# A change to a kernel

A Trainium2 kernel in Tile. Each change is traced through the code before it is run; then its result is given, and at the end why.

## The inputs

From the reference program:

~~~python
D_MODEL = 2048
BATCH = 1
SEQ = 256
DEPTH = 1
CTX_LEN = 256
GRID_W = 64
ATTN_HEADS = 8
ATTN_HEAD_DIM = 64
ATTN_VALUE_DIM = 2 * ATTN_HEAD_DIM
ATTN_WIDTH = ATTN_HEADS * ATTN_VALUE_DIM
QK_WIDTH = 2 * ATTN_HEADS * ATTN_HEAD_DIM
ROPE_THETA = 10000.0
Q_BLOCK = 128
POOL_WINDOWS = (2, 4, 8, 16)
POOL_GROUPS = len(POOL_WINDOWS)
POOL_WIDTH = D_MODEL // 2
POOL_GROUP_DIM = POOL_WIDTH // POOL_GROUPS
N_BRANCHES = 2
D_FF = 4 * D_MODEL
EPS = 1e-6
Q_OFF = 0
K_OFF = Q_OFF + QK_WIDTH
V_OFF = K_OFF + QK_WIDTH
P_OFF = V_OFF + ATTN_WIDTH
G_OFF = P_OFF + POOL_WIDTH
IN_WIDTH = G_OFF + N_BRANCHES * D_MODEL
kernel_name = "hybrid_diffattn_pool_dit_layer"
_drawn_inputs = setup_inputs
def setup_inputs(seed: int = 0) -> dict:
    key = jax.random.key(seed)
    ks = jax.random.split(key, 24)
    f32 = jnp.float32
    def nrm(k, shape, scale):
        return jax.random.normal(k, shape, f32) * scale
    return {
        "x": nrm(ks[0], (BATCH, SEQ, D_MODEL), 1.0),
        "c": nrm(ks[1], (BATCH, D_MODEL), 1.0),
        "ctx": nrm(ks[2], (BATCH, CTX_LEN, D_MODEL), 1.0),
        "c_ctx": nrm(ks[3], (D_MODEL,), 1.0),
        "w_mod": nrm(ks[4], (DEPTH, D_MODEL, 6 * D_MODEL), D_MODEL ** -0.5),
        "b_mod": nrm(ks[5], (DEPTH, 6 * D_MODEL), 0.02),
        "norm_attn_w": 1.0 + nrm(ks[6], (DEPTH, D_MODEL), 0.1),
        "w_in": nrm(ks[7], (DEPTH, D_MODEL, IN_WIDTH), D_MODEL ** -0.5),
        "q_norm_w": 1.0 + nrm(ks[8], (DEPTH, ATTN_HEAD_DIM), 0.1),
        "k_norm_w": 1.0 + nrm(ks[9], (DEPTH, ATTN_HEAD_DIM), 0.1),
        "lambda_q1": nrm(ks[10], (DEPTH, ATTN_HEAD_DIM), 0.1),
        "lambda_k1": nrm(ks[11], (DEPTH, ATTN_HEAD_DIM), 0.1),
        "lambda_q2": nrm(ks[12], (DEPTH, ATTN_HEAD_DIM), 0.1),
        "lambda_k2": nrm(ks[13], (DEPTH, ATTN_HEAD_DIM), 0.1),
        "subln_w": 1.0 + nrm(ks[14], (DEPTH, ATTN_VALUE_DIM), 0.1),
        "pool_w": nrm(ks[15], (DEPTH, POOL_GROUPS, POOL_GROUP_DIM, POOL_GROUP_DIM), POOL_GROUP_DIM ** -0.5),
        "pool_scale": 1.0 + nrm(ks[16], (DEPTH, POOL_WIDTH), 0.1),
        "w_a_up": nrm(ks[17], (DEPTH, ATTN_WIDTH, D_MODEL), ATTN_WIDTH ** -0.5),
        "w_b_up": nrm(ks[18], (DEPTH, POOL_WIDTH, D_MODEL), POOL_WIDTH ** -0.5),
        "w_o": nrm(ks[19], (DEPTH, D_MODEL, D_MODEL), D_MODEL ** -0.5),
        "norm_mlp_w": 1.0 + nrm(ks[20], (DEPTH, D_MODEL), 0.1),
        "w_ff1": nrm(ks[21], (DEPTH, D_MODEL, D_FF), D_MODEL ** -0.5),
        "w_ff2": nrm(ks[22], (DEPTH, D_FF, D_MODEL), D_FF ** -0.5),
    }
def setup_inputs(seed=0):
    import zlib
    import numpy as np
    out = dict(_drawn_inputs(seed))
    spreads = {}
    factors = {'q_norm_w': 4.508,
     'k_norm_w': 3.719,
     'lambda_q1': 200.0,
     'lambda_q2': 158.096,
     'lambda_k2': 8.0}
    for name, (base, spread) in spreads.items():
        noise = np.random.default_rng([zlib.crc32(name.encode()), seed]).standard_normal(out[name].shape)
        drawn = base * np.exp(spread * noise) if base else spread * noise
        out[name] = __import__('jax').numpy.asarray(drawn.astype(out[name].dtype))
    for name, factor in factors.items():
        out[name] = (out[name] * factor).astype(out[name].dtype)
    return out
~~~

## The kernel

This version passes the check below.

~~~python
import math
from functools import partial
from contextlib import ExitStack
import numpy as np
import concourse.bass as bass
import concourse.tile as tile
from concourse import mybir
from concourse._compat import with_exitstack
F32 = mybir.dt.float32
F32R = mybir.dt.float32r
AF = mybir.ActivationFunctionType
ALU = mybir.AluOpType
AX = mybir.AxisListType
P = 128
D = 2048
KT = D // P
T = 256
NH = 8
EPS = 1e-6
LAM0 = 0.8 - 0.6 * math.exp(0.0)
SQ_MAX = 3.39e38
SUM_MAX = 3.385e38
EVERY = 4.4
WINDOWS = (2, 4, 8, 16)
PRM = {}
_o = 0
for _n, _w in (("ident", 128), ("c", 16), ("cc", 16), ("bca", 16), ("bsa", 16), ("nw", 16),
               ("pscale", 8), ("subln", 1), ("edge", 60), ("quads", 2)):
    PRM[_n] = (_o, _o + _w)
    _o += _w
PRM_W = _o
PRQ = {}
_o = 0
for _n, _w in (("cos", 128), ("sin", 128), ("wq", 64), ("wk", 64), ("lq1", 64), ("lk1", 64),
               ("lq2", 64), ("lk2", 64)):
    PRQ[_n] = (_o, _o + _w)
    _o += _w
PRQ_W = _o
@with_exitstack
def layer(ctx: ExitStack, tc, a, out):
    nc = tc.nc
    pool = ctx.enter_context(tc.tile_pool(name="sb", bufs=1))
    psum = ctx.enter_context(tc.tile_pool(name="ps", bufs=8, space=bass.MemoryType.PSUM))
    pe, gp = nc.tensor, nc.gpsimd
    pin = tc.keep_in_program_order
    ordered = [False]
    ordered_pe = [False]
    class Engine:
        def __init__(self, engine, flag):
            self.engine = engine
            self.flag = flag
        def __getattr__(self, name):
            emit = getattr(self.engine, name)
            return (lambda *a, **k: pin(emit(*a, **k))) if self.flag[0] else emit
    act, vec, pe, sp = Engine(nc.scalar, ordered), Engine(nc.vector, ordered), Engine(nc.tensor, ordered_pe), nc.sync
    def bank(name):
        return psum.tile([P, 512], F32, tag="ps", name=name)
    def work(name, shape=None, dt=F32):
        return pool.tile(shape or [P, 512], dt, tag="w2", name=name, bufs=9)
    def s16(name, shape, dt=F32):
        return pool.tile(shape, dt, tag="s16", name=name, bufs=7)
    def s8(name, shape, dt=F32):
        return pool.tile(shape, dt, tag="s8", name=name, bufs=2)
    def small(name, n):
        return pool.tile([P, 16], F32, tag="sm", name=name, bufs=12)[:, 0:n]
    def pairtile(name):
        return s16(name, [P, 2, 8, T], F32R)
    late = [None]
    credit = [0.0]
    credit_rate = [0.0]
    waiting = []
    def later(n, fn):
        waiting.append([n, fn])
    def tick():
        for w in waiting:
            w[0] -= 1
        while waiting:
            due = [w for w in waiting if w[0] <= 0]
            if not due:
                break
            waiting.remove(due[0])
            due[0][1]()
    def flush():
        while waiting:
            waiting.pop(0)[1]()
    def raw_chunk(src, n=1024):
        raw = pool.tile([P, n], F32, tag="raw", name="raw", bufs=5)
        sp.dma_start(raw, src)
        return raw
    def chain(*gens):
        for g in gens:
            yield from g
    stream = []
    def plan(name, *idx, rate=0.0):
        stream.append(((name,) + idx, rate))
    for f in range(KT):
        for i in range(4):
            plan("w_m", f, i)
            if f in (2, 3) and i % 2 == 1:
                plan("cT", 2 * f - 4 + i // 2)
            if (f, i) == (9, 0):
                plan("prq")
        j = 2 if f == 6 else -1 if f == 5 or f % 2 == 0 else f // 2
        if j >= 0:
            plan("w_k", 0, j)
            plan("w_q", 0, j)
    for n, g, rate in (("w_v", 0, 1.5), ("w_q", 1, 1.0), ("w_k", 1, 1.5), ("w_v", 1, 1.5)):
        for ch in range(8):
            plan(n, g, ch, rate=rate)
    for g in range(4):
        for i in range(4):
            plan("w_p", 2 * g + i // 2, i % 2, rate=1.0)
            if g > 1 and i == 1:
                plan("pool_w", g - 2)
    for g in range(4):
        for n, nk in (("w_gb_in", 8), ("w_b", 4), ("w_ga_in", 8), ("w_a", 4)):
            for ch in range(nk):
                plan(n, g, ch, rate=0.42)
                if g == 0 and n == "w_gb_in" and ch in (1, 7):
                    plan("pool_w", 2 if ch == 1 else 3)
    for g in range(4):
        for ch in range(8):
            plan("w_o", g, ch, rate=0.25 if g < 3 else 0.0)
            if g == 0:
                plan("x", ch // 4, ch % 4)
    for b in range(9):
        if b == 0:
            for k in range(KT):
                plan("w_ff1a", k, rate=0.25 if k > 3 else 0.0)
        elif b < 8:
            for i in range(16):
                plan("w_ff1", 8 * b - 8 + i // 2, i % 2, rate=0.25)
        for g in range(4 if b > 0 else 0):
            for ch in range(4):
                plan("w_ff2", b - 1, g, ch, rate=0.25)
    AHEAD = 2
    FIRST_AHEAD = 3
    x1s = []
    first = []
    def x1_tile():
        if not x1s:
            x1s.append(s16("x1", [P, 2, D]))
        return x1s[0]
    loaded = []
    done = [0]
    wide = [None]
    def mod_raw(f, i):
        if f % 2 == 0:
            return pool.tile([P, 1024], F32, tag="raw", name="raw", bufs=5)
        if i > 1:
            return pool.tile([P, 1024], F32, tag="aT", name="raw", bufs=2)
        if i == 0:
            wide[0] = s8("raw", [P, 2, 1024])
        return wide[0][:, i, :]
    def load_next():
        key, rate = stream[len(loaded)]
        src = a[key[0]]
        for i in key[1:]:
            src = src[i]
        if key[0] == "prq":
            nc.sync.dma_start(prq, src)
            loaded.append((key, None, None))
            return
        if key[0] in ("cT", "x"):
            dst = cT[:, 4 * key[1]:4 * key[1] + 4, :] if key[0] == "cT" else x1_tile()[:, key[1], key[2] * 512:key[2] * 512 + 512]
            nc.sync.dma_start(dst, src)
            loaded.append((key, None, None))
            return
        n = src.shape[-1]
        if key[0] == "w_m":
            raw = mod_raw(*key[1:])
            sp.dma_start(raw, src)
            loaded.append((key, raw, raw))
            return
        raw = raw_chunk(src, n)
        if key[:2] == ("w_k", 0):
            if not first:
                first.append(s16("first", [P, 4, 1024], F32R))
            i = 2 * (key[2] % 2)
            hi, lo = first[0][:, i, :], first[0][:, i + 1, :]
        else:
            hi = pool.tile([P, n], F32R, tag="whi", name="whi", bufs=3)
            lo = pool.tile([P, n], F32R, tag="wlo", name="wlo", bufs=3)
        act.copy(hi, raw)
        vec.tensor_sub(lo, raw, hi.bitcast(F32))
        loaded.append((key, hi, lo))
        credit[0] += rate
        credit_rate[0] = rate
        while credit[0] >= 1.0:
            credit[0] -= 1.0
            if late[0] is not None:
                next(late[0], None)
    def wchunk(*key, ahead=AHEAD):
        while len(loaded) < min(done[0] + 1 + ahead, len(stream)) or loaded[done[0]][1] is None:
            if loaded and done[0] < len(loaded) and loaded[done[0]][1] is None:
                done[0] += 1
                continue
            load_next()
        got, hi, lo = loaded[done[0]]
        assert got == key, (got, key)
        loaded[done[0]] = None
        done[0] += 1
        tick()
        return hi, lo
    def split(hi, lo, src):
        act.copy(hi, src)
        vec.tensor_sub(lo, src, hi.bitcast(F32))
    def mm3(o, l_hi, l_lo, r_hi, r_lo, start, stop):
        pe.matmul(o, l_hi, r_hi, start=start, stop=False)
        pe.matmul(o, l_hi, r_lo, start=False, stop=False)
        pe.matmul(o, l_lo, r_hi, start=False, stop=stop)
    def rsq(v, n, div, tag=None):
        mk = (lambda nm: small(nm, n)) if n <= 16 else (lambda nm: work(nm, [P, n]))
        y = mk(tag or "rq_y")
        pin(act.activation(y, v, AF.Ln, scale=div * 2.0 ** -64, bias=epsb))
        act.activation(y, y, AF.Exp, scale=-0.5, bias=ebias)
        t = mk("rq_t")
        vec.scalar_tensor_tensor(t, y, -0.5 * div, y, ALU.mult, ALU.mult)
        vec.scalar_tensor_tensor(t, v, EPS / div, t, ALU.add, ALU.mult)
        vec.scalar_tensor_tensor(y, t, 1.5, y, ALU.add, ALU.mult)
        return y
    prm = pool.tile([P, PRM_W], F32, tag="prm", name="prm")
    prq = s8("prq", [P, PRQ_W])
    nc.sync.dma_start(prm, a["prm"])
    xT = s16("xT", [P, KT, T])
    cT = s16("cT", [P, KT, T])
    for i in range(4):
        nc.sync.dma_start(xT[:, 4 * i:4 * i + 4, :], a["xT"][i])
    def pr(name):
        lo, hi = PRM[name]
        return prm[:, lo:hi]
    def pq(name):
        lo, hi = PRQ[name]
        return prq[:, lo:hi]
    ident = pr("ident")
    ones = pool.tile([P, P], F32R, tag="ones", name="ones")
    vec.memset(ones.bitcast(F32), 1.0)
    ebias = pool.tile([P, 1], F32, tag="ebias", name="ebias")
    vec.memset(ebias, -32.0 * math.log(2.0))
    epsb = pool.tile([P, 1], F32, tag="epsb", name="epsb")
    vec.memset(epsb, EPS * 2.0 ** -64)
    mean = pool.tile([P, P], F32, tag="mean", name="mean")
    vec.memset(mean, 1.0 / P)
    sg = work("sg", [P, 32])
    act.activation(sg, prm[:, PRM["c"][0]:PRM["cc"][1]], AF.Sigmoid)
    tc.keep_in_program_order(act.preload_act_table_set("natural_log_exp_and_others"))
    sil = pool.tile([P, 2, KT], F32, tag="sil", name="sil")
    vec.tensor_mul(sil.rearrange("p a k -> p (a k)"), sg, prm[:, PRM["c"][0]:PRM["cc"][1]])
    cv = work("cv", [P, KT, 32])
    vec.memset(cv, 0.0)
    vec.tensor_copy(cv[:, :, 0:2], sil.rearrange("p a k -> p k a"))
    quads = pr("quads")
    vec.tensor_scalar(pr("bca"), pr("bca"), 1.0, None, ALU.add)
    bias2 = prm[:, PRM["bca"][0]:PRM["bsa"][1]].rearrange("p (a k) -> p a k", a=2)
    tabs = pool.tile([P, 4, 2, 64], F32, tag="tabs", name="tabs")
    wkt = pool.tile([P, 64], F32, tag="wkt", name="wkt")
    nlam = pool.tile([P, 1], F32, tag="nlam", name="nlam")
    sub8 = pool.tile([P, 1], F32, tag="sub8", name="sub8")
    vec.tensor_scalar(sub8, pr("subln"), 1.0 - LAM0, None, ALU.mult)
    def tables():
        vec.tensor_copy(wkt, pq("wk"))
        vec.tensor_scalar(pq("wq"), pq("wq"), 0.125, None, ALU.mult)
        for i, w in enumerate(("wq", "wk")):
            wv = pq(w)
            for t in range(2):
                vec.tensor_mul(tabs[:, 2 * i, t, :], pq("cos")[:, t * 64:t * 64 + 64], wv)
                so = tabs[:, 2 * i + 1, t, :].rearrange("p (a b f) -> p a b f", a=2, b=2)
                si = pq("sin")[:, t * 64:t * 64 + 64].rearrange("p (a b f) -> p a b f", a=2, b=2)
                wr = wv.rearrange("p (a b f) -> p a b f", a=2, b=2)
                for b in range(2):
                    vec.tensor_mul(so[:, :, b, :], si[:, :, b, :], wr[:, :, 1 - b, :])
        lm = work("lm", [P, 2, 64])
        lam2 = small("lam2", 2)
        for i in range(2):
            vec.tensor_mul(lm[:, i, :], pq(f"lq{i + 1}"), pq(f"lk{i + 1}"))
        vec.reduce_sum(lam2, lm, axis=AX.X)
        act.activation(lam2, lam2, AF.Exp)
        vec.tensor_sub(nlam, lam2[:, 1:2], lam2[:, 0:1])
        vec.tensor_scalar(nlam, nlam, -LAM0, None, ALU.add)
    hL = [pairtile(f"hL{i}") for i in range(2)]
    hC = [pairtile(f"hC{i}") for i in range(2)]
    def act_slice(tiles, k, part):
        return tiles[k // 8][:, part, k % 8, :]
    def both(tiles, k):
        return tiles[k // 8][:, :, k % 8, :]
    def tok(tiles, k, part, t):
        return tiles[k // 8][:, part, k % 8, t * P:t * P + P]
    def mod_tile(f, ps):
        raws = [wchunk("w_m", f, i, ahead=FIRST_AHEAD)[0] for i in range(4)]
        c = (f % 2) * T
        for i in range(4):
            for j in range(4):
                k = 4 * i + j
                pe.matmul(ps[32 * j:32 * j + 32, c:c + T], cv[:, k, :], raws[i][:, j * T:j * T + T],
                          start=k < 4, stop=k >= 12)
        rows = work("rows", [P, T])
        act.copy(rows, ps[:, c:c + T])
        return rows
    def mod_columns(f, rows):
        pt = bank("modT")
        for a in range(2):
            pe.matmul(pt[:, 2 * a:2 * a + 2], rows[:, a * P:a * P + P], quads, start=a == 0, stop=a == 1,
                      skip_group_check=True)
        col = small("col", 4)
        act.copy(col, pt[:, 0:4])
        c3 = col.rearrange("p (a c) -> p a c", a=2)
        vec.tensor_add(c3, c3, bias2[:, :, f:f + 1].broadcast_to([P, 2, 2]))
        vec.tensor_scalar(c3[:, 0, :], c3[:, 0, :], pr("nw")[:, f:f + 1], None, ALU.mult)
        return c3
    def hidden(f, t, c3):
        src, h = ((xT, hL), (cT, hC))[t]
        u = work("hw", [P, T])
        ht, k8 = h[f // 8], f % 8
        bias = c3[:, 1, t:t + 1]
        vec.scalar_tensor_tensor(u, src[:, f, :], c3[:, 0, t:t + 1], rms[t], ALU.mult, ALU.mult)
        act.activation(ht[:, 0, k8, :], u, AF.Identity, bias=bias)
        vec.scalar_tensor_tensor(ht[:, 1, k8, :], u, bias, ht[:, 0, k8, :].bitcast(F32), ALU.add, ALU.subtract)
    def tokens(nt):
        return [(hL, 0), (hL, 1), (hC, 0), (hC, 1)][:nt]
    def xmm(banks, toks, k, hi, lo, sl, first, last):
        for ps, (h, t) in zip(banks, toks):
            mm3(ps, tok(h, k, 0, t), tok(h, k, 1, t), hi[:, sl], lo[:, sl], first, last)
    def xstat(w, banks, toks, nk=8, last=1):
        for ch in range(nk - last + 1):
            n = last if ch == nk - last else 1
            chunks = [wchunk(*w, ch + i, ahead=AHEAD - i) for i in range(n)]
            order = [(i, kk, t) for i in range(n) for kk in range(2) for t in range(len(banks))]
            if ch == nk - last:
                order.sort(key=lambda o: o[2])
            groups = [order] if n == 1 else [[o for o in order if o[2] == t] for t in range(len(banks))]
            for group in groups:
                for part in range(2):
                    for i, kk, t in group:
                        k = 2 * (ch + i) + kk
                        h, tt = toks[t]
                        wt = chunks[i][part][:, kk * 512:kk * 512 + 512]
                        if part == 0:
                            pe.matmul(banks[t], tok(h, k, 0, tt), wt, start=k == 0, stop=False)
                            pe.matmul(banks[t], tok(h, k, 1, tt), wt, start=False, stop=False)
                        else:
                            pe.matmul(banks[t], tok(h, k, 0, tt), wt, start=False, stop=k == 2 * nk - 1)
            yield len(banks)
    turned = [0, 0]
    def qk_evac(ps, tt, g, dest, tab, wait):
        raw = work("qraw")
        act.copy(raw, ps)
        sq = work("qsq")
        act.activation(sq, ps, AF.Square)
        ss = small("qss", 8)
        vec.reduce_sum(ss, sq.rearrange("p (h d) -> p h d", d=64), axis=AX.X)
        r = rsq(ss, 8, 1.0 / 64)
        r3 = raw.rearrange("p (h d) -> p h d", d=64)
        vec.tensor_mul(r3, r3, r.unsqueeze(2).broadcast_to([P, 8, 64]))
        if tt < 2:
            sq3 = sq.rearrange("p (h d) -> p h d", d=64)
            for ax in range(2):
                for b in range(2):
                    o = ax * 32 + b * 16
                    i = ax * 32 + (1 - b) * 16
                    vec.tensor_mul(sq3[:, :, o:o + 16], r3[:, :, i:i + 16],
                                   tabs[:, tab + 1, tt, o:o + 16].unsqueeze(1).broadcast_to([P, 8, 16]))
            vec.tensor_mul(r3, r3, tabs[:, tab, tt, :].unsqueeze(1).broadcast_to([P, 8, 64]))
            gp.tensor_add(raw, raw, sq)
        else:
            vec.tensor_mul(r3, r3, wkt.unsqueeze(1).broadcast_to([P, 8, 64]))
        def turn():
            pt = bank("qkT")
            for i in range(4):
                pin(pe.transpose(pt[:, i * P:i * P + P], raw[:, i * P:i * P + P], ident))
            act.copy(dest[:, 4 * g:4 * g + 4, tt * P:tt * P + P], pt.rearrange("p (i t) -> p i t", t=P))
            turned[g] += 1
        later(wait, turn)
    def square_sums(src, eng, sb, i):
        sq = [work("sq") for _ in range(2)]
        for h in range(2):
            k = 4 * i + 2 * h
            xs = src[:, k:k + 2, :].rearrange("p a t -> p (a t)")
            act.activation(sq[h], xs, AF.Square)
        eng.tensor_add(sq[0], sq[0], sq[1])
        return lambda: [pin(pe.matmul(sb[:, 0:T], mean, sq[0][:, h * T:h * T + T], start=(i + h == 0), stop=(i + h == 4)))
                        for h in range(2)]
    fb = {}
    held = {}
    def pair_steps(n, j):
        w = "w_q" if n == "q" else "w_k"
        if w not in fb:
            fb[w] = [bank(f"{w}_{t}") for t in range(4 if n != "q" else 2)]
        hi, lo = held[w, j]
        for kk in range(2):
            k = 2 * j + kk
            for t in range(2):
                t4 = t + (2 if n == "kc" else 0)
                xmm([fb[w][t4]], [tokens(4)[t4]], k, hi, lo, slice(kk * 512, kk * 512 + 512), k == 0, k == KT - 1)
                yield
    def steps(n):
        for _ in range(n):
            next(side, None)
    order = [("kx", 0), ("q", 0), ("kx", 1), ("q", 1), ("kc", 0), ("kc", 1), ("kx", 2), ("q", 2), ("kc", 2)]
    for j in range(3, 7):
        order += [("kx", j), ("q", j), ("kc", j)]
    side = chain(*(pair_steps(*o) for o in order))
    PACE = (0, 0, 4, 4, 6, 6, 8, 8) + (6,) * 8
    cols = {}
    total = []
    def context_squares(i):
        sq = [work("sq") for _ in range(2)]
        for h in range(2):
            act.activation(sq[h], cT[:, 4 * i + 2 * h:4 * i + 2 * h + 2, :].rearrange("p a t -> p (a t)"), AF.Square)
        vec.tensor_add(sq[0], sq[0], sq[1])
        if total:
            vec.tensor_add(total[0], total[0], sq[0])
        else:
            total.append(sq[0])
    context = {4: (0, 1), 5: (2, 3, 4), 6: (5, 6)}
    ordered_pe[0] = True
    sb = bank("ssq")
    for i in range(4):
        square_sums(xT, vec, sb, i)()
    rms = [rsq(sb[:, 0:T], T, P / D, "rms")]
    for f in range(KT):
        if f % 2 == 0:
            ps = bank("mod")
        rows = mod_tile(f, ps)
        if f == 4:
            sq = total[0]
            vec.tensor_add(sq[:, 0:T], sq[:, 0:T], sq[:, T:2 * T])
            sb = bank("ssq")
            pe.matmul(sb[:, 0:T], mean, sq[:, 0:T], start=True, stop=True)
            rms.append(rsq(sb[:, 0:T], T, P / D, "rms"))
        j = 2 if f == 6 else -1 if f == 5 or f % 2 == 0 else f // 2
        if j >= 0:
            for w in ("w_k", "w_q"):
                held[w, j] = wchunk(w, 0, j, ahead=FIRST_AHEAD if j < 7 else 1)
        steps(PACE[f] // 2)
        cols[f] = mod_columns(f, rows)
        steps(PACE[f] - PACE[f] // 2)
        hidden(f, 0, cols[f])
        for k in context.get(f, (f,) if f > 6 else ()):
            hidden(k, 1, cols[k])
        if f in (2, 3):
            for i in range(2):
                context_squares(2 * f - 4 + i)
        if f == 10:
            tables()
    lasts = [pair_steps(n, 7) for n in ("kx", "q", "kc")]
    for _ in range(2):
        for g in lasts:
            next(g)
            next(g)
    ordered_pe[0] = False
    kb, qb = fb["w_k"], fb["w_q"]
    qT = s8("qT", [P, NH, T])
    kT = s16("kT", [P, NH, 2 * T])
    for t in range(4):
        qk_evac(kb[t], t, 0, kT, 2, 3 + t)
    for t in range(2):
        qk_evac(qb[t], t, 0, qT, 0, 6 + t)
    ga_bc = s8("ga_bc", [P, D])
    mods = {}
    parts = []
    def late_gen():
        for name in ("ga", "cm", "sm", "gm"):
            if name == "ga":
                dst = ga_bc
            elif name == "gm":
                mods["gm"] = s8("gm_bc", [P, D])
                dst = mods["gm"]
            else:
                if "sb" not in mods:
                    mods["sb"] = s16("sb", [P, 2, D])
                dst = mods["sb"][:, 0 if name == "cm" else 1, :]
            for half in range(2):
                yield
                for part in parts:
                    if part in waiting:
                        waiting.remove(part)
                        part[1]()
                acc = pool.tile([P, 1024], F32, tag="macc", name="macc", bufs=1)
                gp.memset(acc, 0.0)
                nc.gpsimd.dma_start(acc[0:1, :], a["b_" + name][half])
                norm_w = []
                for k in range(KT):
                    raw = raw_chunk(a["w_" + name][half, k])
                    if name == "cm" and k == 8:
                        for q in range(2):
                            norm_w.append(work("nmw"))
                            nc.gpsimd.dma_start(norm_w[q], a["nmw"][2 * half + q])
                    later(2 if credit_rate[0] < 1 else 1, partial(late_part, acc, raw, k))
                    parts.append(waiting[-1])
                    if k == KT - 1:
                        o = dst[:, half * 1024:half * 1024 + 1024]
                        later(2 if credit_rate[0] < 1 else 1, partial(late_split, acc, norm_w, o))
                        parts.append(waiting[-1])
                    yield
    def late_part(acc, raw, k):
        pin(vec.scalar_tensor_tensor(acc, raw, sil[:, 0, k:k + 1], acc, ALU.mult, ALU.add))
    def late_split(acc, norm_w, o):
        for q in range(2):
            part = partial(late_half, q, acc, norm_w, o)
            if q == 0:
                part()
            else:
                later(2, part)
                parts.append(waiting[-1])
    def late_half(q, acc, norm_w, o):
        ah, al = work("ah", dt=F32R), work("al", dt=F32R)
        split(ah, al, acc[:, q * 512:q * 512 + 512])
        later(3, partial(late_sum, ah, al, norm_w[q] if norm_w else None, o[:, q * 512:q * 512 + 512]))
    def late_sum(ah, al, wr, o):
        ps = bank("late")
        pin(pe.matmul(ps, ones, ah, start=True, stop=False))
        pe.matmul(ps, ones, al, start=False, stop=True)
        if wr is not None:
            vec.scalar_tensor_tensor(o, ps, 1.0, wr, ALU.add, ALU.mult)
        else:
            act.copy(o, ps)
    late[0] = late_gen()
    v = s16("v", [P, 4, 1024])
    values = [0]
    def v_group(g):
        bs = [bank(f"v{g}_{t}") for t in range(4)]
        for ch, w in enumerate(xstat(("w_v", g), bs, tokens(4))):
            yield w if g == 0 or ch > 1 else 2 * ch
        for t in range(4):
            act.copy(v[:, t, g * 512:g * 512 + 512], bs[t])
        values[0] += 4
    def k_group(g):
        bs = [bank(f"k{g}_{t}") for t in range(4)]
        for ch, w in enumerate(xstat(("w_k", g), bs, tokens(4))):
            if ch < 7:
                yield w
        for t in range(4):
            qk_evac(bs[t], t, g, kT, 2, 3 + t)
        yield w
    def q_group(g):
        bs = [bank(f"q{g}_{t}") for t in range(2)]
        for _ in xstat(("w_q", g), bs, tokens(2)):
            yield 0
        for t in range(2):
            qk_evac(bs[t], t, g, qT, 0, 4 + t)
    oT = pairtile("oT")
    heads = [0]
    aTs = {}
    ob = {}
    def scores(h, qt):
        pp, mx, sm = [], small("mx", 2), small("sm2", 2)
        bs = []
        for p in range(2):
            ps = bank("sc")
            sl = slice(64 * p, 64 * p + 64)
            pe.matmul(ps, qT[sl, h, qt * P:qt * P + P], kT[sl, h, :], start=True, stop=True)
            vec.reduce_max(mx[:, p:p + 1], ps, axis=AX.X, negate=True)
            bs.append(ps)
        for p in range(2):
            e = work("e")
            act.activation(e, bs[p], AF.Exp, bias=mx[:, p:p + 1], accum_out=sm[:, p:p + 1])
            pp.append(e)
        r = small("rs", 2)
        vec.reciprocal(r, sm)
        vec.tensor_mul(r[:, 1:2], r[:, 1:2], nlam)
        act.activation(pp[1], pp[1], AF.Copy, scale=r[:, 1:2])
        vec.scalar_tensor_tensor(pp[0], pp[0], r[:, 0:1], pp[1], ALU.mult, ALU.add)
        return pp[0]
    def a_transpose(h, qt, at):
        if qt == 0:
            aTs[h] = pool.tile([P, 4, T], F32, tag="aT", name="aT", bufs=2)
        pt = bank("aTp")
        for i in range(4):
            pin(pe.transpose(pt[:, i * P:i * P + P], at[:, i * P:i * P + P], ident))
        act.copy(aTs[h][:, :, qt * P:qt * P + P], pt.rearrange("p (i t) -> p i t", t=P))
    def av(h):
        assert h < values[0]
        if h % 2 == 0:
            ob[h // 2] = bank("ob")
        ps = ob[h // 2]
        for kc in range(4):
            pe.matmul(ps[:, (h % 2) * T:(h % 2) * T + T], v[:, kc, h * P:h * P + P], aTs[h][:, kc, :],
                      start=(kc == 0), stop=(kc == 3))
        if h % 2 == 1:
            osb = work("osb")
            act.copy(osb, ps)
            sq = work("osq")
            act.activation(sq, ps, AF.Square)
            gp.tensor_scalar(sq, sq, SQ_MAX, None, ALU.min)
            def norm():
                sp = bank("osum")
                pin(pe.matmul(sp, mean, sq, start=True, stop=True))
                r = rsq(sp, 512, 1.0)
                vec.scalar_tensor_tensor(r, sp, SUM_MAX / P, r, ALU.is_lt, ALU.mult)
                vec.scalar_tensor_tensor(osb, osb, sub8, r, ALU.mult, ALU.mult)
                o2 = osb.rearrange("p (a t) -> p a t", t=T)
                split(oT[:, 0, h - 1:h + 1, :], oT[:, 1, h - 1:h + 1, :], o2)
                heads[0] += 2
            later(5, norm)
    def attention(h0, h1):
        units = [(h, qt) for h in range(h0, h1) for qt in range(2)]
        behind = []
        for u in units + [None, None]:
            while u and turned[u[0] // 4] < 6 or len(behind) == 2 and behind[0][1] == 1 and values[0] < behind[0][0]:
                yield
            if u:
                behind.append((*u, scores(*u)))
            if len(behind) > 2 or not u:
                h, qt, at = behind.pop(0)
                a_transpose(h, qt, at)
                if qt == 1 and h > h0:
                    av(h - 1)
            yield
        av(h1 - 1)
        yield
    ybh = [None]
    diff = []
    def pooling():
        yb = pairtile("yb")
        ybh[0] = yb
        diff.clear()
        for g, w in enumerate(WINDOWS):
            ps = bank("pin")
            for i in range(2):
                for kc in range(2):
                    hi, lo = wchunk("w_p", 2 * g + i, kc)
                    for kk in range(8):
                        k = 8 * kc + kk
                        sl = slice(kk * P, kk * P + P)
                        mm3(ps[:, i * T:i * T + T], hi[:, sl], lo[:, sl], act_slice(hL, k, 0), act_slice(hL, k, 1),
                            k == 0, k == KT - 1)
                    if g > 1 and i == 0 and kc == 1:
                        pool_out(g - 2)
                    yield 2
            s0 = 8 - w // 2
            sums = []
            for i in range(2):
                src, oth = work("za", [P, T + 16]), work("zb", [P, T + 16])
                gp.memset(src[:, 0:8], 0.0)
                gp.memset(src[:, T + 8:T + 16], 0.0)
                act.copy(src[:, 8:T + 8], ps[:, i * T:i * T + T])
                step, n = 1, T + 16
                while step < w:
                    n -= step
                    gp.tensor_add(oth[:, 0:n], src[:, 0:n], src[:, step:step + n])
                    src, oth = oth, src
                    step *= 2
                sums.append(src[:, s0:s0 + T])
            later(3 if g < 3 else 6, partial(pool_diff, g, w, ps, sums))
    def pool_diff(g, w, ps, sums):
        d = work("d")
        n0, n1 = w // 2, w // 2 - 1
        e0 = PRM["edge"][0] + sum(x - 1 for x in WINDOWS[:g]) * 2
        for i, s in enumerate(sums):
            pin(vec.tensor_mul(s[:, 0:n0], s[:, 0:n0], prm[:, e0:e0 + n0]))
            if n1:
                vec.tensor_mul(s[:, T - n1:T], s[:, T - n1:T], prm[:, e0 + n0:e0 + n0 + n1])
            sl = slice(i * T, i * T + T)
            vec.scalar_tensor_tensor(d[:, sl], s, 1.0 / w, ps[:, sl], ALU.mult, ALU.subtract)
        diff.append((work("dh", dt=F32R), work("dl", dt=F32R)))
        later(1, partial(split, *diff[-1], d))
    def pool_out(g):
        dh, dl = diff[g]
        wh, wl = wchunk("pool_w", g)
        pd = bank("pd")
        for i in range(2):
            for k in range(2):
                sl = slice(k * T + i * P, k * T + i * P + P)
                mm3(pd[:, i * T:i * T + T], wh[:, sl], wl[:, sl], dh[:, k * T:k * T + T],
                    dl[:, k * T:k * T + T], k == 0, k == 1)
        y = work("py", [P, 2, T])
        for i in range(2):
            act.activation(y[:, i, :], pd[:, i * T:i * T + T], AF.Copy, scale=pr("pscale")[:, 2 * g + i:2 * g + i + 1])
        split(ybh[0][:, 0, 2 * g:2 * g + 2, :], ybh[0][:, 1, 2 * g:2 * g + 2, :], y)
    mix = []
    def gates():
        for g in range(4):
            if g % 2 == 0:
                mix.append(pairtile(f"mix{g // 2}"))
            part = []
            for gname, wname in (("w_gb_in", "w_b"), ("w_ga_in", "w_a")):
                pg = [bank(f"pg{t}") for t in range(2)]
                for ch, w in enumerate(xstat((gname, g), pg, tokens(2))):
                    if g == 0 and gname == "w_gb_in" and ch == 1:
                        pool_out(2)
                    yield w
                sgm = [work("sgm") for _ in range(2)]
                for t in range(2):
                    act.activation(sgm[t], pg[t], AF.Sigmoid)
                if g == 0 and gname == "w_gb_in":
                    pool_out(3)
                if wname == "w_a":
                    assert heads[0] == NH
                src = [oT] if wname == "w_a" else [ybh[0]]
                py = [bank(f"pyy{t}") for t in range(2)]
                yield from xstat((wname, g), py, [(src, 0), (src, 1)], nk=4)
                for t in range(2):
                    vec.tensor_mul(sgm[t], sgm[t], py[t])
                part.append(sgm)
            for t in range(2):
                vec.tensor_add(part[0][t], part[0][t], part[1][t])
            later(4, partial(mix_turn, g, part[0]))
    def mix_turn(g, part):
        m = mix[g // 2]
        for i in range(2):
            pt = bank("mixT")
            for t in range(2):
                for kk in range(2):
                    f = (2 * i + kk) * P
                    pin(pe.transpose(pt[:, kk * T + t * P:kk * T + t * P + P], part[t][:, f:f + P], ident))
            k8 = 4 * (g % 2) + 2 * i
            split(m[:, 0, k8:k8 + 2, :], m[:, 1, k8:k8 + 2, :], pt.rearrange("p (a t) -> p a t", t=T))
    def run(bulk, side, every):
        n = -every
        for w in bulk:
            n += w
            while n >= every:
                n -= every
                next(side, None)
    run(v_group(0), iter(()), 1)
    run(chain(q_group(1), k_group(1), v_group(1), pooling(), gates()), attention(0, 8), EVERY)
    tc.keep_in_program_order(act.preload_act_table_set("natural_log_exp_and_others"))
    x1 = x1_tile()
    ssq = small("ssq8", 8)
    yt = s16("yt", [P, 2, D])
    def scaled(g):
        gs = slice(g * 512, g * 512 + 512)
        for t in range(2):
            vec.tensor_mul(yt[:, t, gs], x1[:, t, gs], mods["sb"][:, 0, gs])
    for g in range(4):
        bs = [bank(f"wo{t}") for t in range(2)]
        for _ in xstat(("w_o", g), bs, [(mix, 0), (mix, 1)], last=2 if g == 3 else 1):
            pass
        gs = slice(g * 512, g * 512 + 512)
        if g == 3:
            while "gm" not in mods:
                next(late[0])
        ordered[0] = g == 3
        for t in range(2):
            tmp = work("xtmp")
            vec.tensor_mul(tmp, bs[t], ga_bc[:, gs])
            vec.tensor_add(x1[:, t, gs], tmp, x1[:, t, gs])
            sq = work("x1sq")
            act.activation(sq, x1[:, t, gs], AF.Square, accum_out=ssq[:, 4 * t + g:4 * t + g + 1])
        if g == 3:
            rv = small("rv", 2)
            vec.reduce_sum(rv, ssq.rearrange("p (t g) -> p t g", g=4), axis=AX.X)
            r2 = rsq(rv, 2, 1.0 / D)
            flush()
        else:
            scaled(g)
    h2 = [pairtile(f"h2_{i}") for i in range(2)]
    def shifted(kp):
        fs = slice(kp * T, kp * T + T)
        for t in range(2):
            vec.scalar_tensor_tensor(yt[:, t, fs], yt[:, t, fs], r2[:, t:t + 1], mods["sb"][:, 1, fs],
                                     ALU.mult, ALU.add)
    def hidden2(kp):
        pt = bank("h2T")
        for t in range(2):
            for kk in range(2):
                pe.transpose(pt[:, kk * T + t * P:kk * T + t * P + P],
                             yt[:, t, kp * T + kk * P:kp * T + kk * P + P], ident)
        k8 = (2 * kp) % 8
        ht = h2[kp // 4]
        split(ht[:, 0, k8:k8 + 2, :], ht[:, 1, k8:k8 + 2, :], pt.rearrange("p (a t) -> p a t", t=T))
    acc = s16("acc", [P, 2, D])
    acts = {}
    def ff1_first():
        bs = [bank(f"f1_{i}") for i in range(4)]
        for k in range(KT):
            if k == 1:
                hidden2(1)
            if k % 2 == 0 and 0 < k < 14:
                shifted(k // 2 + 1)
                hidden2(k // 2 + 1)
            if ordered[0]:
                shifted(0)
                hidden2(0)
                shifted(1)
                hi, lo = wchunk("w_ff1a", 0, ahead=1)
                ordered[0] = False
                scaled(3)
            else:
                hi, lo = wchunk("w_ff1a", k)
            for f in range(8):
                sl = slice(f * P, f * P + P)
                o = bs[f // 2][:, (f % 2) * T:(f % 2) * T + T]
                mm3(o, hi[:, sl], lo[:, sl], act_slice(h2, k, 0), act_slice(h2, k, 1),
                    k == 0 and f % 2 == 0, k == KT - 1 and f % 2 == 1)
        at = pairtile("act")
        acts[0] = at
        for i in range(4):
            r = work("relu")
            act.activation(r, bs[i], AF.Relu)
            sq = work("rsq2")
            gp.tensor_mul(sq, r, r)
            split(at[:, 0, 2 * i:2 * i + 2, :], at[:, 1, 2 * i:2 * i + 2, :], sq.rearrange("p (a t) -> p a t", t=T))
    def ff1(b):
        at = pairtile("act")
        acts[b] = at
        for i in range(4):
            s = work("f1s")
            for j in range(2):
                f = 8 * b - 8 + 2 * i + j
                ps = bank("f1")
                for kc in range(2):
                    hi, lo = wchunk("w_ff1", f, kc)
                    for kk in range(8):
                        k = 8 * kc + kk
                        pe.matmul(ps, hi[:, kk * P:kk * P + P], both(h2, k), start=k == 0, stop=False)
                    for kk in range(8):
                        k = 8 * kc + kk
                        pe.matmul(ps[:, T:2 * T], lo[:, kk * P:kk * P + P], act_slice(h2, k, 0), start=False,
                                  stop=k == KT - 1)
                c = work("f1c", [P, T])
                act.copy(c, ps[:, T:2 * T])
                vec.tensor_add(s[:, j * T:j * T + T], ps[:, 0:T], c)
            sq = work("rsq2")
            r = work("relu")
            act.activation(r, s, AF.Relu)
            gp.tensor_mul(sq, r, r)
            split(at[:, 0, 2 * i:2 * i + 2, :], at[:, 1, 2 * i:2 * i + 2, :], sq.rearrange("p (a t) -> p a t", t=T))
    def ff2(b):
        at = [acts[b]]
        for g in range(4):
            bs = [bank(f"f2_{t}") for t in range(2)]
            for _ in xstat(("w_ff2", b, g), bs, [(at, 0), (at, 1)], nk=4, last=2 if b == 7 and g == 3 else 1):
                pass
            gs = slice(g * 512, g * 512 + 512)
            for t in range(2):
                if b == 0:
                    act.copy(acc[:, t, gs], bs[t])
                elif b < 7:
                    vec.tensor_add(acc[:, t, gs], bs[t], acc[:, t, gs])
                else:
                    n = 256 if g == 3 else 512
                    for c in range(0, 512, n):
                        o = work("o", [P, n])
                        cs = slice(g * 512 + c, g * 512 + c + n)
                        vec.tensor_mul(o, bs[t][:, c:c + n], mods["gm"][:, cs])
                        vec.tensor_add(o, o, acc[:, t, cs])
                        nc.sync.dma_start(out[t * P:t * P + P, cs], o)
    ff1_first()
    for b in range(8):
        if b < 7:
            ff1(b + 1)
        else:
            for g in range(4):
                gs = slice(g * 512, g * 512 + 512)
                for t in range(2):
                    gp.tensor_mul(acc[:, t, gs], acc[:, t, gs], mods["gm"][:, gs])
                    gp.tensor_add(acc[:, t, gs], acc[:, t, gs], x1[:, t, gs])
        ff2(b)
def _xs(w):
    k, n = w.shape
    return w.reshape(k // 256, 2, P, n // 512, 512).transpose(3, 0, 2, 1, 4).reshape(n // 512, k // 256, P, 1024)
def _ws(w):
    k, n = w.shape
    return w.reshape(k // 1024, 8, P, n // P, P).transpose(3, 0, 2, 1, 4).reshape(n // P, k // 1024, P, 1024)
def _ko(w):
    k, n = w.shape
    return w.reshape(k // P, P, n // 1024, 1024).transpose(2, 0, 1, 3)
def _cols(v):
    return v.reshape(-1, P).T
def _layout(inp):
    f = {k: np.asarray(v) for k, v in inp.items()}
    m = {}
    def put(name, arr):
        m[name] = np.ascontiguousarray(arr)
    for n, s in (("xT", "x"), ("cT", "ctx")):
        put(n, f[s][0].T.reshape(4, 4, P, T).transpose(0, 2, 1, 3))
    put("x", f["x"][0].reshape(2, P, 4, 512).transpose(0, 2, 1, 3))
    wm, bm = f["w_mod"][0], f["b_mod"][0]
    chunk = {n: slice(i * D, (i + 1) * D) for i, n in enumerate(("sa", "ca", "ga", "sm", "cm", "gm"))}
    both = np.stack([wm[:, chunk[n]].reshape(4, 4, P, KT, 128) for n in ("ca", "sa")], 4)
    put("w_m", both.transpose(3, 0, 2, 1, 4, 5).reshape(KT, 4, P, 1024))
    for n in ("ga", "cm", "sm", "gm"):
        put("w_" + n, _ko(wm[:, chunk[n]]))
        put("b_" + n, bm[chunk[n]].reshape(2, 1, 1024))
    put("nmw", np.broadcast_to(f["norm_mlp_w"][0].reshape(4, 1, 512), (4, P, 512)))
    wi = f["w_in"][0]
    put("w_q", _xs(wi[:, 0:1024]))
    put("w_k", _xs(wi[:, 1024:2048]))
    put("w_v", _xs(wi[:, 2048:3072]))
    put("w_p", _ws(wi[:, 3072:4096]))
    put("w_ga_in", _xs(wi[:, 4096:6144]))
    put("w_gb_in", _xs(wi[:, 6144:8192]))
    put("pool_w", f["pool_w"][0].reshape(4, 2, P, T).transpose(0, 2, 1, 3).reshape(4, P, 512))
    put("w_a", _xs(f["w_a_up"][0]))
    put("w_b", _xs(f["w_b_up"][0]))
    put("w_o", _xs(f["w_o"][0]))
    put("w_ff1a", _ko(f["w_ff1"][0][:, :1024])[0])
    put("w_ff1", _ws(f["w_ff1"][0][:, 1024:]))
    w2 = f["w_ff2"][0].reshape(8, 1024, D)
    put("w_ff2", np.stack([_xs(w2[b]) for b in range(8)]))
    edge = []
    t = np.arange(T)
    for w in WINDOWS:
        cnt = np.clip(t + w // 2, 0, T) - np.clip(t - w // 2, 0, T)
        e = np.float32(w) / cnt.astype(np.float32)
        ee = np.concatenate([e[:w // 2], e[T - (w // 2 - 1):] if w > 2 else e[:0]])
        edge.append(np.concatenate([ee, np.zeros(2 * (w - 1) - len(ee), np.float32)]))
    edge = np.concatenate(edge)
    pc = {"ident": np.eye(P, dtype=np.float32), "c": _cols(f["c"][0]), "cc": _cols(f["c_ctx"]),
          "bsa": _cols(bm[chunk["sa"]]), "bca": _cols(bm[chunk["ca"]]), "nw": _cols(f["norm_attn_w"][0]),
          "pscale": _cols(f["pool_scale"][0]), "subln": f["subln_w"][0][:, None],
          "edge": np.broadcast_to(edge, (P, len(edge))), "quads": np.tile(np.eye(32, 2, dtype=np.float32), (4, 1))}
    prm = np.zeros((P, PRM_W), np.float32)
    for n, v in pc.items():
        lo = PRM[n][0]
        prm[:, lo:lo + v.shape[1]] = v
    m["prm"] = prm
    inv = (np.float32(10000.0) ** (-np.arange(0, 32, 2, dtype=np.float32) / np.float32(32))).astype(np.float32)
    row = (t // 64).astype(np.float32)[:, None] * inv[None]
    col = (t % 64).astype(np.float32)[:, None] * inv[None]
    cos = np.concatenate([np.cos(row), np.cos(row), np.cos(col), np.cos(col)], 1)
    sin = np.concatenate([-np.sin(row), np.sin(row), -np.sin(col), np.sin(col)], 1)
    pc = {"cos": cos.reshape(2, P, 64).transpose(1, 0, 2).reshape(P, 128),
          "sin": sin.reshape(2, P, 64).transpose(1, 0, 2).reshape(P, 128),
          "wq": f["q_norm_w"], "wk": f["k_norm_w"], "lq1": f["lambda_q1"], "lk1": f["lambda_k1"],
          "lq2": f["lambda_q2"], "lk2": f["lambda_k2"]}
    prq = np.zeros((P, PRQ_W), np.float32)
    for n, v in pc.items():
        lo, hi = PRQ[n]
        prq[:, lo:hi] = np.broadcast_to(v, (P, hi - lo))
    m["prq"] = prq
    return m
def kernel(**inputs):
    import concourse.bacc as bacc
    from concourse.bass_utils import run_bass_kernel_spmd
    arrays = _layout(inputs)
    nc = bacc.Bacc("TRN2", target_bir_lowering=False, num_devices=1)
    aps = {n: nc.dram_tensor(f"in_{n}_dram", v.shape, mybir.dt.from_np(v.dtype), kind="ExternalInput").ap()
           for n, v in arrays.items()}
    out = nc.dram_tensor("out_0_dram", (T, D), F32, kind="ExternalOutput").ap()
    with tile.TileContext(nc) as tc:
        layer(tc, aps, out)
    r = run_bass_kernel_spmd(nc, [{f"in_{n}_dram": v for n, v in arrays.items()}], core_ids=[0])
    return r.results[0]["out_0_dram"].reshape(1, T, D)
~~~

## The check

Each version is built for the chip and then run in the instruction-level simulator with its race detector on. The run must end, and the outputs must be finite and agree with the reference within bounds. A version can fail by a data race, a semaphore race, a deadlock, NaN or inf, wrong values, a read of memory that it has not written, or a refusal by the build. The simulator fills memory that was never written with NaN and refuses most reads of bytes that still belong to an earlier tile. Tile gives a tile its slot at its first write; tiles of one tag take their slots in the order in which the code first writes them, while other ready work may be reordered; a deadlock over slots is found when the kernel is built.

## Change 1, to the kernel above

~~~diff
--- before.py
+++ after.py
@@ -109,13 +109,13 @@
             plan(n, g, ch, rate=rate)
     for g in range(4):
         for i in range(4):
-            plan("w_p", 2 * g + i // 2, i % 2, rate=1.0)
+            plan("w_p", 2 * g + i // 2, i % 2, rate=0.5)
             if g > 1 and i == 1:
                 plan("pool_w", g - 2)
     for g in range(4):
         for n, nk in (("w_gb_in", 8), ("w_b", 4), ("w_ga_in", 8), ("w_a", 4)):
             for ch in range(nk):
-                plan(n, g, ch, rate=0.42)
+                plan(n, g, ch, rate=0.5)
                 if g == 0 and n == "w_gb_in" and ch in (1, 7):
                     plan("pool_w", 2 if ch == 1 else 3)
     for g in range(4):
@@ -505,7 +505,7 @@
     def late_half(q, acc, norm_w, o):
         ah, al = work("ah", dt=F32R), work("al", dt=F32R)
         split(ah, al, acc[:, q * 512:q * 512 + 512])
-        later(3, partial(late_sum, ah, al, norm_w[q] if norm_w else None, o[:, q * 512:q * 512 + 512]))
+        later(4, partial(late_sum, ah, al, norm_w[q] if norm_w else None, o[:, q * 512:q * 512 + 512]))
     def late_sum(ah, al, wr, o):
         ps = bank("late")
         pin(pe.matmul(ps, ones, ah, start=True, stop=False))
@@ -641,7 +641,7 @@
                     src, oth = oth, src
                     step *= 2
                 sums.append(src[:, s0:s0 + T])
-            later(3 if g < 3 else 6, partial(pool_diff, g, w, ps, sums))
+            later(4 if g < 3 else 6, partial(pool_diff, g, w, ps, sums))
     def pool_diff(g, w, ps, sums):
         d = work("d")
         n0, n1 = w // 2, w // 2 - 1
~~~

### Trace

1. Hunks in order.
   - `w_p` rate 1.0 to 0.5: `credit` and `credit_rate`, so when `late_gen` runs (tags "raw", "macc", "w2").
   - Gate rate 0.42 to 0.5: the same state.
   - `late_half`: `late_sum` after 4 ticks, not 3; `ah`, `al` ("w2") and a PSUM bank.
   - `pooling`: `pool_diff` after 4 ticks for g < 3; `sums` ("w2") and bank "pin".

2. Does the late stream still supply its results? The rates before `w_o` add to 44 + 16·0.5 + 96·0.5 = 100, against 44 + 16 + 40.32 = 100.32. One credit is lost while `late[0]` is None. Each half takes 17 `next` calls, so "cm" is issued by call 68 and "gm" opens at call 103. `while "gm" not in mods: next(late[0])` covers that, and `flush()` runs before `shifted` reads the "sm" half. The values arrive as before.

3. Is `diff[g]` filled before `pool_out(g)`? Write T0..T15 for the `w_p` ticks and G0.. for the gate ticks.
   - Group 0: queued after T3, fires at T7; its split runs at T8, and `pool_out(0)` comes after T9.
   - Group 1: T8, T9, the `pool_w` tick, then T10 fires; split at T11, `pool_out(1)` after T13.
   - Group 2: T12, T13, `pool_w`, then T14; split at T15, `pool_out(2)` after G1.
   - Group 3 keeps 6: G4, split G5, read after the eighth gate chunk.

   No index error and no unwritten `dh`.

4. Is `macc` (bufs=1) overwritten early? Before `gp.memset(acc, 0.0)`, every entry of `parts` still in `waiting` is run, including the second `late_half` appended on the way. `late_sum` reads `ah`, `al`, not `acc`. That closes it.

5. Raw slots: a rate below 1 makes `later(2 ...)`, at one late chunk per two stream chunks. At most about two late raws are pending of five. Fine.

6. s16: `sb` now gets its first write after `yb`. Live then: hL0, hL1, kT, v, oT, yb, sb; that is seven at most. mix0 needs kT or v freed, and attention ends at G1, before mix0 is written. `hC` ends with `v_group(1)`. No growth.

7. "w2" has 9 slots. The nmw pair is loaded at call 44, in the last `w_v` call. Call 51 (k=15) now comes with the last `w_p` load, in the `pool_w` call after T13. The split fires at T14, the second half at G0, and the sums at G2 and G4. Formerly the pair was gone by about T10.

8. Attention steps fall after T1, T3, T6, T8, T10, T12 and T14. `av(3)` makes osb/osq after T1 (norm T6); `av(5)` after T10 (norm T14).
   - After T3: nmw 2 + behind 2 + osb/osq 2 + sums peak 3 = 9.
   - T6 norm: 2 + 2 + sums 2 + osb, y, t 3 = 9.
   - T8: nmw 2, behind 2, sums 2, d, dh, dl = 9. The step after it wants 10 in code order, but `a_transpose` frees an older tile without the new one.

9. After T11: nmw 2, behind 2, osb/osq 2, dh/dl 2, sums peak 3 = 11 in code order, two short. Is it a cycle? Releases that need none of the waiting za/zb: the pinned transposes of head 7 after T12 free one tile; the `pool_out(1)` matmuls free dh and dl; the norm matmul on `sq` frees another. Their banks (pin, aTp, pd, osum) fit in 8. Ready work may move ahead, so the two slots appear.

10. At G0: nmw 2, ah/al 2, dh/dl 2, sums 2, plus new ah/al 2 = 10. `pool_out(2)`'s matmuls free dh/dl and do not need that pair. After G1 `av(7)` wants osb/osq, and `late_sum` for the first half, already ready, frees ah, al and nmw[0]. By G6 the count is near 5.

11. In the gates: sgm 4 + nmw 2 + ah/al 4 = 10 at worst. `late_sum` waits on its own split, a bank and, by its pin, the PE instruction traced before it; pg and pyy hold four. No cycle follows.

12. Operands, engines and arithmetic are unchanged; only issue moments move, and the semaphores are Tile's. Step 6 of attention, after `k_group`'s four `qk_evac` raws, already reaches 10 in code order and is resolved by `a_transpose`, consistent with step 9.

13. Forecast: the version should pass. The riskiest point is the za/zb allocation after T11, with the nmw pair still held; it is closed by the transposes in `a_transpose` and the `mm3` reads in `pool_out`. What remains is a slot deadlock at the build.

Verdict before the run: it passes the check (chance of passing: 66 in 100).

### Result

The version passed the check. It also gave the right result on a Trainium2 chip.

## Why change 1 passed

A near version deadlocked:

~~~text
DeadlockException: Deadlock detected!
Tile macc_3747 (needed by I-3748, InstMemset from kernel.py::479) is waiting for a slot of tag 'macc' (without tag= or offset=, a tile's tag is its name) of pool 'sb' (bufs=1); all of that tag's slots are held by macc_2446.
Tile dl_3442 (needed by I-3492, InstTensorTensor from kernel.py::207) is waiting for a slot of tag 'w2' of pool 'sb' (bufs=9); all of that tag's slots are held by d_3434, dh_3441, e_3402, nmw_2795, nmw_2797, osb_3421, osq_3423, zb_3468, zb_3476.
[cut]
~~~

From that version to this one:

~~~diff
--- before.py
+++ after.py
@@ -642,5 +642,5 @@
                     step *= 2
                 sums.append(src[:, s0:s0 + T])
-            later(5 if g < 3 else 6, partial(pool_diff, g, w, ps, sums))
+            later(4 if g < 3 else 6, partial(pool_diff, g, w, ps, sums))
     def pool_diff(g, w, ps, sums):
         d = work("d")
~~~

The tightest place is group 2 of `pooling()` in tag "w2" (bufs=9). The code rule is that same-tag tiles get slots in first-write order.

`pool_diff` for group 1 is queued after T7. With `later(4 if g < 3 else 6, ...)` it runs at T10 (T8, T9, the `pool_w` tick, T10), and its `split` at T11. So `dh` and `dl` are written before group 2's `za`/`zb`, and `d` is then free. The two operands of `pool_out(1)` therefore exist, and its matmuls can release them without another "w2" slot.

With 5 it runs at T11 and its `split` at T12, after group 2's sums. The near run's message shows that: `dl_3442` waits while `d_3434`, `dh_3441`, `e_3402`, `nmw_2795`, `nmw_2797`, `osb_3421`, `osq_3423`, `zb_3468` and `zb_3476` fill nine slots. `d` cannot go before `dl` is written, and the `zb` sums wait for the next `pool_diff`, whose own `d` queues behind `dl`. `macc_2446` likely stays held because its `ah`/`al` also queue behind `dl`. Why `osq` and `e` stay held is not shown, the message being cut. The rate of 0.5 keeps the `nmw` pair alive here; formerly it was gone by about T10.

The trace in hindsight. Step 9 decided it, on step 3's count ("split at T11"): it found the group 2 sums two slots short and closed that with `pool_out(1)` freeing `dh` and `dl`. It did not say that the split coming before those sums is what makes this possible.

Step 7 is false in "the sums at G2 and G4": the `wchunk("pool_w", g)` in `pool_out(2)` ticks after G1, so `late_sum` runs at that tick and at G3. Step 10's "already ready" after G1 fits the recount. Step 8 is also false in placing attention steps after T3 and T14: the float 4.4 in `EVERY` lies slightly above 4.4, so the running `n` stays just below `every` there, and those steps fall after T4 and T15. Its tile counts do not depend on this.

The pass settles the slot doubts of steps 8 to 11. Step 12's "already reaches 10" lists no holders, so it stands as a guess.

To carry over. When a change moves a deferred write among tiles of one tag, recount which tick it lands on, and check that the last tile a consumer needs is first written before the next group's tiles take the remaining slots.
